# A change to a kernel

A Trainium2 kernel in raw Bass for eight cores. Each change is traced through the code before it is run; then its result is given, and at the end why.

## The inputs

From the reference program:

~~~python
D_MODEL = 2048
BATCH = 8
SEQ = 2048
DEPTH = 1
DEC_BATCH = 16
DEC_SEQ = 32
PAST_LEN = 2048
CHUNK = 64
D_M = D_MODEL // 2
H_M = 4
DH_M = D_M // H_M
D_H = D_MODEL // 2
DH_H = 128
H_H = D_H // DH_H
CONV_W = 4
D_FF = 4 * D_MODEL
EPS = 1e-6
kernel_name = "hybrid_mlstm_hgrn2_streaming_step"
def setup_inputs(seed: int = 0) -> dict:
    key = jax.random.key(seed)
    ks = jax.random.split(key, 24)
    _, n_in = _split_points()
    nrm = jax.random.normal
    b_if = jnp.concatenate([
        0.1 * nrm(ks[7], (DEPTH, H_M)),
        jnp.broadcast_to(jnp.linspace(3.0, 6.0, H_M), (DEPTH, H_M)) + 0.1 * nrm(ks[8], (DEPTH, H_M)),
    ], axis=-1)
    return {
        "x_prompt": nrm(ks[0], (BATCH, SEQ, D_MODEL), jnp.float32),
        "x_sample": nrm(ks[1], (DEC_BATCH, DEC_SEQ, D_MODEL), jnp.float32),
        "cache_mlstm_conv": nrm(ks[2], (DEPTH, DEC_BATCH, CONV_W - 1, 2 * D_M), jnp.float32),
        "state_mlstm_C": 0.3 * nrm(ks[3], (DEPTH, DEC_BATCH, H_M, DH_M, DH_M), jnp.float32),
        "state_mlstm_n": 0.3 * nrm(ks[4], (DEPTH, DEC_BATCH, H_M, DH_M), jnp.float32),
        "state_mlstm_m": 0.5 * nrm(ks[5], (DEPTH, DEC_BATCH, H_M), jnp.float32),
        "state_hgrn_S": 0.3 * nrm(ks[6], (DEPTH, DEC_BATCH, H_H, DH_H, DH_H), jnp.float32),
        "g_mix": 1.0 + 0.02 * nrm(ks[9], (DEPTH, D_MODEL)),
        "w_in": nrm(ks[10], (DEPTH, D_MODEL, n_in)) * D_MODEL ** -0.5,
        "b_if": b_if,
        "w_conv": nrm(ks[11], (DEPTH, CONV_W, 2 * D_M)) * CONV_W ** -0.5,
        "b_conv": 0.02 * nrm(ks[12], (DEPTH, 2 * D_M)),
        "g_mnorm": 1.0 + 0.02 * nrm(ks[13], (DEPTH, H_M, DH_M)),
        "g_hnorm": 1.0 + 0.02 * nrm(ks[14], (DEPTH, D_H)),
        "hgrn_lb_logits": 0.5 * nrm(ks[15], (DEPTH + 1, D_H)),
        "w_branch_a": nrm(ks[16], (DEPTH, D_M, D_MODEL)) * D_M ** -0.5,
        "w_branch_b": nrm(ks[17], (DEPTH, D_H, D_MODEL)) * D_H ** -0.5,
        "w_out": nrm(ks[18], (DEPTH, D_MODEL, D_MODEL)) * D_MODEL ** -0.5,
        "g_ffn": 1.0 + 0.02 * nrm(ks[19], (DEPTH, D_MODEL)),
        "w_ff1": nrm(ks[20], (DEPTH, D_MODEL, D_FF)) * D_MODEL ** -0.5,
        "w_ff2": nrm(ks[21], (DEPTH, D_FF, D_MODEL)) * D_FF ** -0.5,
        "g_final": 1.0 + 0.02 * nrm(ks[22], (D_MODEL,)),
    }
~~~

## The kernel

This version passes the check below. Parts that the changes do not touch are left out, as marked.

~~~python
import numpy as np
from contextlib import ExitStack
import concourse.bass as bass
import concourse.mybir as mybir
from concourse.bass_utils import run_bass_kernel_spmd
F32 = mybir.dt.float32
BF16 = mybir.dt.bfloat16
AF = mybir.ActivationFunctionType
ALU = mybir.AluOpType
D = 2048
NCORE = 8
SEQ = 2048
EPS = 1e-6
C_QK, C_V, C_OM, C_IF, C_FH, C_IH, C_QH, C_GH, C_GA, C_GB = 0, 2048, 3072, 4096, 4104, 5128, 6152, 7176, 8200, 10248
NPART = 4
NHALF = 6
PAGE = 256
U_K, U_Q, U_V, U_QH, U_IH, U_FH, U_OM, U_GH, U_P3, U_OUT, U_FF = 0, 2, 4, 6, 8, 10, 12, 14, 16, 28, 32
CO_ID, CO_MNEG, CO_M01, CO_SEL, CO_BM = 0, 128, 256, 384, 896
CW = 900
PO_GMIX, PO_GFFN, PO_GHN, PO_GMN, PO_WCONV, PO_BCONV, PO_LBL, PO_BIF = 0, 16, 32, 40, 48, 112, 128, 144
PW = 146
class Res:
    __slots__ = ("name", "lw", "rd", "excl")
    def __init__(self, name, excl=False):
        self.name = name
        self.lw = None
        self.rd = {}
        self.excl = excl
class Sched:
    def __init__(self, nc, es):
        self.nc = nc
        self.es = es
        self.eng = {"pe": nc.tensor, "act": nc.scalar, "dve": nc.vector, "pool": nc.gpsimd, "sp": nc.sync}
        self.sem = {}
        self.cnt = {}
        for e in ("pe", "act", "dve"):
            self.sem[e] = es.enter_context(nc.semaphore("sem_" + e))
            self.cnt[e] = 0
        self.seen = {e: {} for e in self.eng}
        self.dsem = {}
        self.dcnt = {}
    def _wait(self, e, tok):
        key, sem, val = tok
        if self.seen[e].get(key, 0) >= val:
            return
        self.eng[e].wait_ge(sem, val)
        self.seen[e][key] = val
    def _deps(self, e, reads, writes):
        deps = {}
        def add(tok):
            if tok is None:
                return
            key = tok[0]
            if key == e and e == "pe":
                return
            if key not in deps or deps[key][2] < tok[2]:
                deps[key] = tok
# ... lines 59 to 66 left out
    def _commit(self, tok, reads, writes):
        for r in reads:
            r.rd[tok[0]] = tok
        for r in writes:
            r.lw = tok
            r.rd = {}
    def op(self, e, fn, reads=(), writes=()):
        writes = list(writes) + [r for r in reads if r.excl]
        reads = [r for r in reads if not r.excl]
        self._deps(e, reads, writes)
        ins = fn()
        self.cnt[e] += 1
        ins.then_inc(self.sem[e], 1)
        tok = (e, self.sem[e], self.cnt[e])
        self._commit(tok, reads, writes)
        return tok
    def dma(self, q, semname, out, in_, reads=(), writes=()):
        if semname not in self.dsem:
            self.dsem[semname] = self.es.enter_context(self.nc.semaphore("dq_" + semname))
            self.dcnt[semname] = 0
        key = "dma_" + semname
        if self.dcnt[semname]:
            self._wait(q, (key, self.dsem[semname], self.dcnt[semname]))
        self._deps(q, reads, writes)
        ins = self.eng[q].dma_start(out=out, in_=in_)
        self.dcnt[semname] += 16
        ins.then_inc(self.dsem[semname], 16)
        tok = (key, self.dsem[semname], self.dcnt[semname])
        self._commit(tok, reads, writes)
        return tok
    def finish(self):
        toks = [(e, self.sem[e], self.cnt[e]) for e in ("pe", "act", "dve") if self.cnt[e] > 0]
        toks += [("dma_" + n, s, self.dcnt[n]) for n, s in self.dsem.items() if self.dcnt[n] > 0]
        for e in ("pe", "act", "dve", "sp"):
            for t in toks:
                if t[0] != e:
                    self._wait(e, t)
class Buf:
    def __init__(self, name, tensor, nbytes):
        self.t = tensor
        self.nbytes = nbytes
        self.pages = [Res(f"{name}.{i}") for i in range((nbytes + PAGE - 1) // PAGE)]
    def v(self, off, dt, *shape):
        return View(self, off, dt, shape)
# ... lines 111 to 132 left out
    def __getitem__(self, k):
        return self.ap[k]
    def p(self, i=None, j=None):
        if i is None:
            lo, hi = self.off, self.off + self.nb
        else:
            lo = self.off + i * self.step
            hi = self.off + (i + 1 if j is None else j) * self.step
        return self.buf.pages[lo // PAGE:(hi + PAGE - 1) // PAGE]
def build_program():
    nc = bass.Bass("TRN2", target_bir_lowering=False)
    es = ExitStack()
    dt_in = lambda name, shape: nc.dram_tensor(name, list(shape), F32, kind="ExternalInput").ap()
    dt_out = lambda name, shape: nc.dram_tensor(name, list(shape), F32, kind="ExternalOutput").ap()
# ... lines 147 to 149 left out
    cC = dt_in("cC", (2, 128, 2048))
    cn = dt_in("cn", (2, 128, 8))
    cm = dt_in("cm", (4, 2))
    cS = dt_in("cS", (2, 128, 1024))
# ... lines 154 to 161 left out
    o_C_p = dt_out("o_C_p", (128, 2048))
    o_n_p = dt_out("o_n_p", (128, 8))
    o_m_p = dt_out("o_m_p", (4, 1))
    o_S_p = dt_out("o_S_p", (128, 1024))
    o_conv_s = dt_out("o_conv_s", (128, 96))
    o_C_s = dt_out("o_C_s", (2, 128, 2048))
    o_n_s = dt_out("o_n_s", (2, 128, 8))
    o_m_s = dt_out("o_m_s", (4, 2))
    o_S_s = dt_out("o_S_s", (2, 128, 1024))
    es.enter_context(nc.allow_non_contiguous_dma(reason="blocked scratch layouts"))
    def buf(name, nbytes):
        return Buf(name, es.enter_context(nc.sbuf_tensor(name, [128, nbytes // 4], F32)), nbytes)
    def sb(name, dt, *shape):
        n = 4 if dt == F32 else 2
        for s in shape:
            n *= s
        return buf(name, (n + 3) // 4 * 4).v(0, dt, *shape)
    wslot = [sb(f"wslot{i}", BF16, 8, 512) for i in range(NHALF)]
    b_xt, b_uh, b_ht, b_hg, b_aa = buf("xt", 32768), buf("uh", 16384), buf("ht", 16384), buf("hg", 16384), buf("aa", 16384)
    b_rr = buf("rr", 30720)
    Cm = sb("Cm", F32, 4, 2, 256)
    Cbf = sb("Cbf", BF16, 4, 2, 256)
    Sm = sb("Sm", F32, 8, 128)
    Sbf = sb("Sbf", BF16, 8, 128)
    nm = sb("nm", F32, 4, 2)
# ... lines 187 to 202 left out
    ones5 = sb("ones5", BF16, 2)
    ones_f = sb("ones_f", F32, 128)
    wif = sb("wif", BF16, 16, 8)
    lb_t, oml_t, noml_t = sb("lb_t", F32, 8), sb("oml_t", F32, 8), sb("noml_t", F32, 8)
# ... lines 207 to 211 left out
    Pt0 = sb("Pt0", BF16, 4, 128)
    gtm = sb("gtm", F32, 4, 16)
    decb = sb("decb", F32, 4, 4)
    sm = sb("sm", F32, 8, 4)
    den_sb = sb("den_sb", F32, 8)
    ssq4 = sb("ssq4", F32, 5, 4)
    aref = sb("aref", F32, 3, 4)
    psb = [es.enter_context(nc.psum_tensor(f"psb{i}", [128, 512], F32)) for i in range(8)]
    PB = [[Res(f"psbank{b}", excl=True)] for b in range(8)]
    def PSF(bank, off, n, parts=128):
        return psb[bank][0:parts, off:off + n]
    def PSB(bank, off, n, parts=128):
        return psb[bank][0:parts, :].bitcast(BF16)[:, off:off + n]
    S = Sched(nc, es)
    act_e, dve_e, pe_e = nc.scalar, nc.vector, nc.tensor
    dres = {}
    def DR(*key):
        if key not in dres:
            dres[key] = Res(str(key))
        return [dres[key]]
    def ACT(out, in_, func, reads, writes, **kw):
        return S.op("act", lambda: act_e.activation(out=out, in_=in_, func=func, **kw), reads, writes)
    def ACOPY(out, in_, reads, writes):
        return S.op("act", lambda: act_e.copy(out=out, in_=in_), reads, writes)
    def VCOPY(out, in_, reads, writes):
        return S.op("dve", lambda: dve_e.tensor_copy(out=out, in_=in_), reads, writes)
    def TT(out, in0, in1, op, reads, writes):
        return S.op("dve", lambda: dve_e.tensor_tensor(out=out, in0=in0, in1=in1, op=op), reads, writes)
    def TS(out, in0, s1, s2, op0, op1, reads, writes):
        if op1 is None:
            return S.op("dve", lambda: dve_e.tensor_scalar(out=out, in0=in0, scalar1=s1, scalar2=None, op0=op0), reads, writes)
        return S.op("dve", lambda: dve_e.tensor_scalar(out=out, in0=in0, scalar1=s1, scalar2=s2, op0=op0, op1=op1), reads, writes)
    def STT(out, in0, scalar, in1, op0, op1, reads, writes):
        return S.op("dve", lambda: dve_e.scalar_tensor_tensor(out=out, in0=in0, scalar=scalar, in1=in1, op0=op0, op1=op1), reads, writes)
    def SCAN(out, d0, d1, init, op0, op1, reads, writes):
        return S.op("dve", lambda: dve_e.tensor_tensor_scan(out=out, data0=d0, data1=d1, initial=init, op0=op0, op1=op1), reads, writes)
    def MEMSET(ap, val, writes):
        return S.op("dve", lambda: dve_e.memset(ap, val), (), writes)
    def MM(groups, reads, writes):
        def fn():
            ins = None
            for out, pairs in groups:
                n = len(pairs)
                for i, (l, r) in enumerate(pairs):
                    ins = pe_e.matmul(out, lhsT=l, rhs=r, start=(i == 0), stop=(i == n - 1))
            return ins
        return S.op("pe", fn, reads, writes)
    def TR(items, reads, writes):
        def fn():
            ins = None
            for out, in_, ident in items:
                ins = pe_e.transpose(out=out, in_=in_, identity=ident)
            return ins
        return S.op("pe", fn, reads, writes)
    tiles = [dict(kind="p", id=t, LB=128, NB=4, TT=512) for t in range(4)]
    TS_ = dict(kind="s", id=4, LB=32, NB=2, TT=64)
    for T in tiles + [TS_]:
        t, LB, NB, TT_ = T["id"], T["LB"], T["NB"], T["TT"]
        dr = lambda n, shape, dt: nc.dram_tensor(f"{n}{t}", list(shape), dt, kind="Internal").ap()
        T["kS"], T["qS"], T["qhS"] = (dr(n, (NB, 128, 8, LB), BF16) for n in ("kS", "qS", "qhS"))
        T["vS"], T["iS"] = (dr(n, (TT_, 1024), BF16) for n in ("vS", "iS"))
        T["fS"] = dr("fS", (NB, 128, 8, LB), F32)
        T["gS"] = dr("gS", (4, 2, TT_), F32)
        if T["kind"] == "p" and t > 0:
            T["hS"] = dr("hS", (128, 16, 512), BF16)
        p = T["kind"] == "p"
        T["hm"] = b_hg.v(0, BF16, 8, 512) if p else hgs.buf.v(0, BF16, 8, 64)
        T["oh"] = b_hg.v(8192, BF16, 8, 512) if p else hgs.buf.v(1024, BF16, 8, 64)
        T["hT"] = (b_ht.v(0, BF16, 16, 512), b_xt.v(16384, BF16, 16, 512), b_xt.v(0, BF16, 16, 512), b_ht.v(0, BF16, 16, 512), hTs)[t]
    P12U = [("V", 0), ("K", 0), ("V", 1), ("K", 1), ("QH", 0), ("Q", 0), ("QH", 1), ("Q", 1), ("IH", 0), ("IH", 1), ("FH", 0), ("FH", 1)]
    UB = {"K": U_K, "Q": U_Q, "V": U_V, "QH": U_QH, "IH": U_IH, "FH": U_FH}
    u12 = lambda lo, hi: [UB[k] + u for k, u in P12U[lo:hi]]
    u3, u4, uf = list(range(12, 28)), list(range(28, 32)), list(range(32, 64))
    fill = [(0, 4), (4, 8), (8, 12)]
    order = u12(0, 12) * 3
    for t in range(4):
        order += u3 + u4 + (u12(*fill[t]) if t < 3 else []) + uf
    ws = {"issued": 0, "next": 0}
    def ws_take(ids):
        i = ws["next"]
        assert order[i:i + len(ids)] == list(ids), (i, order[i:i + len(ids)], ids)
        while ws["issued"] < min(2 * len(order), 2 * i + NHALF):
            h = ws["issued"]
            s = h % NHALF
            if h == 2:
                S._deps("pool", ws["gate"], ())
            S.dma("pool", f"w{s}", wslot[s][:].rearrange("p a b -> p (a b)"), wu[order[h // 2], :, (h % 2) * 4096:(h % 2 + 1) * 4096],
                  (), wslot[s].p())
            ws["issued"] += 1
        ws["next"] += len(ids)
        out = []
        for m in range(len(ids)):
            lo, hi = wslot[(2 * (i + m)) % NHALF], wslot[(2 * (i + m) + 1) % NHALF]
            out.append((lambda kc, c0, c1, lo=lo, hi=hi: (lo if kc < 8 else hi)[:, kc % 8, c0:c1], lo.p() + hi.p()))
        return out
    lanes = {"a": [], "n": []}
    bg = {"acc": 0.0, "rate": 1.0, "last": "n"}
    def pull(only=None):
        names = [only] if only else (["n", "a"] if bg["last"] == "a" else ["a", "n"])
        for nm_ in names:
            q = lanes[nm_]
            while q:
                try:
                    next(q[0])
                    bg["last"] = nm_
                    return True
                except StopIteration:
                    q.pop(0)
        return False
    def tick():
        bg["acc"] += bg["rate"]
        while bg["acc"] >= 1.0:
            bg["acc"] -= 1.0
            if not pull():
                bg["acc"] = 0.0
    def drain(only=None):
        while pull(only):
            pass
    dbank = {"i": 0}
    def nbank():
        dbank["i"] = (dbank["i"] + 1) % 4
        return dbank["i"]
    xb = {"i": 0}
    def xbank():
        xb["i"] = (xb["i"] + 1) % 4
        return 4 + xb["i"]
    def dense_fm(wt, j, src, r_src, n, kcs=range(16), kw0=0):
        w, r_w = wt
        bank = nbank()
        MM([(PSF(bank, 0, n), [(w(kw0 + i, j * 128, (j + 1) * 128), src[:, kc, 0:n]) for i, kc in enumerate(kcs)])], r_w + r_src, PB[bank])
        return bank
    def tb_pages(v, k0, k1, t0, m):
        if v.step != 1024 or m != 128:
            return v.p(k0, k1)
        return [v.buf.pages[(v.off + kc * 1024 + t0 * 2) // PAGE] for kc in range(k0, k1)]
    def dense_tm(wt, src, t0, m):
        w, r_w = wt
        bank = nbank()
        MM([(PSF(bank, 0, 512, m), [(src[:, kc, t0:t0 + m], w(kc, 0, 512)) for kc in range(16)])], r_w + tb_pages(src, 0, 16, t0, m), PB[bank])
        return bank
    def norm_block(xap, r_x, LB, xn, sc, gcol, dst, t0):
        r_s = ssq.p()
        sq = ssq[0:LB, sc:sc + 1]
        ACT(xn[0:LB, :], xap, AF.Square, r_x, xn.p() + r_s, accum_out=sq)
        ACT(sq, sq, AF.Ln, r_s + eps_t.p(), r_s, scale=1.0 / D, bias=eps_t[0:LB, :])
        ACT(sq, sq, AF.Exp, r_s, r_s, scale=-0.5)
        TS(xn[0:LB, :], xap, sq, None, ALU.mult, None, r_x + r_s, xn.p())
        yield
        for half in range(2):
            bank = xbank()
            TR([(PSB(bank, c8 * 128, LB), xn[0:LB, (half * 8 + c8) * 128:(half * 8 + c8 + 1) * 128], ident_b[0:LB, 0:LB]) for c8 in range(8)],
               xn.p() + ident_b.p(), PB[bank])
            gb = par[:, gcol + half * 8:gcol + half * 8 + 8].unsqueeze(2).broadcast_to([128, 8, LB])
            TT(dst[:, half * 8:half * 8 + 8, t0:t0 + LB], PSB(bank, 0, 1024).rearrange("p (a c) -> p a c", a=8)[:, :, 0:LB], gb, ALU.mult,
               PB[bank] + par.p(), tb_pages(dst, half * 8, half * 8 + 8, t0, LB))
            if half == 0:
                yield
        yield
    def norm1(T, xviews, xnviews, blocks=None):
        LB = T["LB"] if T["kind"] == "p" else 64
        nb = 4 if T["kind"] == "p" else 1
        src = xp[T["id"] * 512:(T["id"] + 1) * 512, :] if T["kind"] == "p" else xs
        n = len(xviews)
        def load(b):
            xv = xviews[b % n]
            S.dma("sp", f"xl{b % n}", xv[0:LB, :], src[b * LB:(b + 1) * LB, :], (), xv.p())
        for b in range(min(n, nb)):
            load(b)
        yield
        yield
        for b in range(nb):
            xv = xviews[b % n]
            dst, t0 = (T["hT"], b * LB) if blocks is None else (blocks[b % 2], 0)
            yield from norm_block(xv[0:LB, :], xv.p(), LB, xnviews[b % len(xnviews)], b, PO_GMIX, dst, t0)
            if blocks is not None:
                S.dma("sp", f"hs{b % 2}", T["hS"][:, :, b * LB:(b + 1) * LB], dst[:], dst.p(), DR("H", T["id"], b))
            if b + n < nb:
                load(b + n)
                yield
        if T["kind"] == "p" and blocks is None and T["id"] > 0:
            S.dma("sp", "hs0", T["hS"].rearrange("p a b -> p (a b)"), T["hT"][:].rearrange("p a b -> p (a b)"), T["hT"].p(),
                  sum((DR("H", T["id"], b) for b in range(4)), []))
    def hload(t):
        T = tiles[t]
        T["hT"] = b_ht.v(0, BF16, 16, 512)
        S.dma("sp", "hld", T["hT"][:].rearrange("p a b -> p (a b)"), T["hS"].rearrange("p a b -> p (a b)"),
              sum((DR("H", t, b) for b in range(4)), []), T["hT"].p())
    def p12(ctxs, lo, hi, cvbuf, cvoff, nst, pre=None):
        stg = {"i": 0}
        cv = {"i": 0}
        for (kind, u) in P12U[lo:hi]:
            (wt,) = ws_take([UB[kind] + u])
            for T in ctxs:
                p = T["kind"] == "p"
                LB, NB, n, tid = T["LB"], T["NB"], T["TT"], T["id"]
                hT, r_hT = T["hT"], T["hT"].p()
                base = b_aa if p else hgs.buf
                stoff = (lambda k: k * 4096) if p else (lambda k: k * 1024)
                if kind in ("K", "Q", "QH"):
                    stg["i"] = (stg["i"] + 1) % nst
                    st = base.v(stoff(stg["i"]), BF16, NB, 4, LB)
                    late = []
                    for j in range(4):
                        bank = dense_fm(wt, j, hT, r_hT, n)
                        ps = PSF(bank, 0, n)
                        dst = st[:, :, j, :]
                        if kind == "QH":
                            ACOPY(dst, ps.rearrange("p (a b) -> p a b", a=NB), PB[bank], st.p())
                        else:
                            cv["i"] ^= 1
                            ns, sl = (1, 512) if p else (2, 32)
                            o = cvoff + cv["i"] * 4112
                            pad, acc = cvbuf.v(o, F32, ns, sl + 3), cvbuf.v(o + 2064, F32, ns, sl)
                            sg = cvbuf.v(cvoff + 8224, F32, ns, sl) if cv["i"] else rq.buf.v(0, F32, ns, sl)
                            hist = hist_p if p else hist_s
                            c16 = u * 4 + j + (0 if kind == "Q" else 8)
# ... lines 428 to 431 left out
                            VCOPY(tl[:, c16, :, :], pad[:, :, sl:sl + 3], pad.p(), tl.p(c16))
                            ACT(acc[:], pad[:, :, 3:3 + sl], AF.Identity, pad.p() + par.p(), acc.p(), scale=wc(3),
                                bias=par[:, PO_BCONV + c16:PO_BCONV + c16 + 1])
                            for ii in (2, 1, 0):
                                STT(acc[:], pad[:, :, ii:ii + sl], wc(ii), acc[:], ALU.mult, ALU.add, pad.p() + acc.p() + par.p(), acc.p())
                            def fin(acc=acc, sg=sg, dst=dst):
                                ACT(sg[:], acc[:], AF.Sigmoid, acc.p(), sg.p())
                                sp_ = lambda v: v[:].rearrange("p a b -> p (a b)").rearrange("p (a b) -> p a b", a=NB)
                                STT(dst, sp_(acc), 1.0 if kind == "Q" else 1.0 / 16.0, sp_(sg), ALU.mult, ALU.mult, acc.p() + sg.p(), st.p())
                            if late:
                                late.pop()()
                            late.append(fin)
                        if p:
# ... lines 445 to 447 left out
                    dd = T[{"K": "kS", "Q": "qS", "QH": "qhS"}[kind]]
                    S.dma("sp", f"st{'p' if p else 's'}{stg['i']}", dd[:, :, u * 4:u * 4 + 4, :].rearrange("b p c l -> p b (c l)"),
                          st[:].rearrange("p b c l -> p b (c l)"), st.p(), DR(kind, tid, u))
                elif kind in ("V", "IH"):
                    stg["i"] = (stg["i"] + 1) % nst
                    mb, m = (4, 128) if p else (1, 64)
                    st = base.v(stoff(stg["i"]), BF16, mb, 512)
                    for b in range(mb):
                        if pre is not None and (kind, u) == P12U[0]:
                            pre(b)
                        bank = dense_tm(wt, hT, b * m, m)
                        ACOPY(st[0:m, b, :], PSF(bank, 0, 512, m), PB[bank], st.p(b))
                        if p:
                            tick()
                    dd = T["vS" if kind == "V" else "iS"]
                    S.dma("sp", f"st{'p' if p else 's'}{stg['i']}", dd[:, u * 512:(u + 1) * 512].rearrange("(b p) n -> p b n", p=m),
                          st[0:m, :, :], st.p(), DR(kind, tid, u))
                else:
                    for jp in range(2):
                        stg["i"] = (stg["i"] + 1) % nst
                        st = base.v(stoff(stg["i"]), F32, NB, 2, LB)
                        for jj in range(2):
                            bank = dense_fm(wt, jp * 2 + jj, hT, r_hT, n)
                            ACT(st[:, :, jj, :], PSF(bank, 0, n).rearrange("p (a b) -> p a b", a=NB), AF.Sigmoid, PB[bank], st.p())
                            if p:
                                tick()
                        c0 = u * 4 + jp * 2
                        S.dma("sp", f"st{'p' if p else 's'}{stg['i']}", T["fS"][:, :, c0:c0 + 2, :].rearrange("b p c l -> p b (c l)"),
                              st[:].rearrange("p b c l -> p b (c l)"), st.p(), DR("FH", tid, u * 2 + jp))
            if (kind, u) == ("Q", 1):
                for T in ctxs:
                    p = T["kind"] == "p"
                    n, tid, hT = T["TT"], T["id"], T["hT"]
                    g = (b_aa.v(12288, F32, 2, 512) if p else rq.buf.v(0, F32, 2, 64))
                    for gi in range(2):
                        bank = nbank()
                        MM([(PSF(bank, 0, n, 4), [(wif[:, kc, gi * 4:gi * 4 + 4], hT[:, kc, 0:n]) for kc in range(16)])], wif.p() + hT.p(), PB[bank])
                        ACT(g[0:4, gi, :], PSF(bank, 0, n, 4), AF.Identity, PB[bank] + par.p(), g.p(), bias=par[0:4, PO_BIF + gi:PO_BIF + gi + 1])
                    S.dma("sp", f"gst{T['kind']}", T["gS"], g[0:4, :, :], g.p(), DR("G", tid))
                    if p:
                        T["rm_ready"]()
    R_KIN = 0
    rm_in = lambda b, LB: (b_rr.v((b % 2) * 8192, BF16, 8, LB), b_rr.v((b % 2) * 8192 + 2048, BF16, 8, LB), b_rr.v((b % 2) * 8192 + 4096, BF16, 1024))
    def rh_in(b, LB):
        o = ((b + (LB == 32)) % 2) * 8192
        return b_rr.v(o, BF16, 8, LB), b_rr.v(o + 2048, BF16, 1024), b_rr.v(o + 4096, F32, 8, LB)
    R_NEGM, R_T = 14336, 16384
    def rm_gates(T):
        LB, NB, n, tid = T["LB"], T["NB"], T["TT"], T["id"]
        p = T["kind"] == "p"
        row = lambda i, k=1: b_rr.v(R_T + i * 2048, F32, k, n)
        gv = b_rr.v(R_T, F32, 2, n)
        r1 = lambda i: b_rr.v(R_T + 4096 + i * 2048, F32, n)
        negM = b_rr.v(R_NEGM, F32, n)
        t1, F_, G_, M_, e1 = r1(0), r1(1), r1(2), r1(3), r1(4)
        rexp = b_rr.v(6144, F32, 4, 4)
        S.dma("sp", "gin", gv[0:4, :, :], T["gS"], DR("G", tid), gv.p())
        q = slice(0, 4)
        yield
        yield
        yield
        ACT(t1[q, :], gv[q, 1, :], AF.Abs, gv.p(), t1.p())
        ACT(t1[q, :], t1[q, :], AF.Exp, t1.p(), t1.p(), scale=-1.0)
        ACT(t1[q, :], t1[q, :], AF.Ln, t1.p() + ones_f.p(), t1.p(), bias=ones_f[q, 0:1])
        yield
        TS(F_[q, :], gv[q, 1, :], 0.0, None, ALU.min, None, gv.p(), F_.p())
        TT(t1[q, :], F_[q, :], t1[q, :], ALU.subtract, F_.p() + t1.p(), t1.p())
        yield
        if p:
            SCAN(F_[q, :], ones_f[q, 0:1].broadcast_to([4, n]), t1[q, :], 0.0, ALU.mult, ALU.add, ones_f.p() + t1.p(), F_.p())
        else:
            SCAN(F_[q, :], segs[q, 0:n], t1[q, :], 0.0, ALU.mult, ALU.add, segs.p() + t1.p(), F_.p())
# ... lines 520 to 522 left out
        else:
            for b in range(NB):
                cs = slice(b * LB, (b + 1) * LB)
                SCAN(M_[q, cs], G_[q, cs], G_[q, cs], m_ins[q, b:b + 1], ALU.max, ALU.max, G_.p() + m_ins.p(), M_.p())
        yield
        TS(negM[q, :], M_[q, :], -1.0, None, ALU.mult, None, M_.p(), negM.p())
        for b in range(NB):
            cs = slice(b * LB, (b + 1) * LB)
            if p:
# ... lines 532 to 559 left out
    def rm_load(T, b):
        LB, tid = T["LB"], T["id"]
        kin, qin, vin = rm_in(b, LB)
        S.dma("sp", f"kin{b % 2}", kin[:].rearrange("p c l -> p (c l)"), T["kS"][b].rearrange("p c l -> p (c l)"), DR("K", tid, 0) + DR("K", tid, 1), kin.p())
        S.dma("sp", f"qin{b % 2}", qin[:].rearrange("p c l -> p (c l)"), T["qS"][b].rearrange("p c l -> p (c l)"), DR("Q", tid, 0) + DR("Q", tid, 1), qin.p())
        S.dma("sp", f"vin{b % 2}", vin[0:LB, :], T["vS"][b * LB:(b + 1) * LB, :], DR("V", tid, 0) + DR("V", tid, 1), vin.p())
    def rm_block(T, b):
        LB, tid = T["LB"], T["id"]
        l = slice(0, LB)
# ... lines 569 to 642 left out
    def rh_load(T, b):
        LB, tid = T["LB"], T["id"]
        qh, iin, fin = rh_in(b, LB)
        S.dma("sp", f"qhin{b % 2}", qh[:].rearrange("p c l -> p (c l)"), T["qhS"][b].rearrange("p c l -> p (c l)"), DR("QH", tid, 0) + DR("QH", tid, 1), qh.p())
        S.dma("sp", f"iin{b % 2}", iin[0:LB, :], T["iS"][b * LB:(b + 1) * LB, :], DR("IH", tid, 0) + DR("IH", tid, 1), iin.p())
        S.dma("sp", f"fin{b % 2}", fin[:].rearrange("p c l -> p (c l)"), T["fS"][b].rearrange("p c l -> p (c l)"),
              sum((DR("FH", tid, i) for i in range(4)), []), fin.p())
    def rh_block(T, b):
        LB = T["LB"]
        l = slice(0, LB)
        MID = LB // 2 - 1
# ... lines 654 to 661 left out
        for u in range(2):
# ... lines 663 to 715 left out
            ACOPY(fu, o4, PB[6], r_f)
            for jj in range(4):
                j = j0 + jj
                STT(Sm[:, j, :], Sm[:, j, :], aref[:, 2, jj:jj + 1], PSF(7, jj * 128, 128), ALU.mult, ALU.add, Sm.p(j) + aref.p() + PB[7], Sm.p(j))
            S.op("dve", lambda: dve_e.tensor_reduce(out=ss[:, u, :], in_=e_[:].rearrange("p a b -> p b a"), axis=mybir.AxisListType.X, op=ALU.add),
                 e_.p(), ss.p(u))
            ACOPY(Sbf[:, j0:j0 + 4, :], Sm[:, j0:j0 + 4, :], Sm.p(j0, j0 + 4), Sbf.p(j0, j0 + 4))
            yield
        if T.get("sp"):
            yield
        MM([(PSF(5, 0, LB), [(ones_f[:, :], ss[:, 0, :]), (ones_f[:, :], ss[:, 1, :])])], ones_f.p() + ss.p(), PB[5])
        rs = b_rr.v(R_T + 13312, F32, LB)
        ACT(rs[:], PSF(5, 0, LB), AF.Ln, PB[5] + eps_t.p(), rs.p(), scale=1.0 / 1024.0, bias=eps_t[:, :])
        ACT(rs[:], rs[:], AF.Exp, rs.p(), rs.p(), scale=-0.5)
        for u in range(2):
            TT(T["oh"][:, 4 * u:4 * u + 4, b * LB:(b + 1) * LB], fin[:, 4 * u:4 * u + 4, :], rs[:].unsqueeze(1).broadcast_to([128, 4, LB]), ALU.mult,
               fin.p(4 * u, 4 * u + 4) + rs.p(), T["oh"].p(4 * u, 4 * u + 4))
        yield
    def rec_p(T):
        rm_load(T, 0)
        yield from rm_gates(T)
        for b in range(T["NB"]):
            if b + 1 < T["NB"]:
                rm_load(T, b + 1)
            elif T.get("rh_ok"):
                rh_load(T, 0)
            ok = T.get("rh_ok")
            yield from rm_block(T, b)
        while not T.get("rh_ok"):
            yield
        if not ok:
            rh_load(T, 0)
        for b in range(T["NB"]):
            if b + 1 < T["NB"]:
                rh_load(T, b + 1)
            yield from rh_block(T, b)
        if T["id"] == 3:
            S.dma("sp", "oCp", o_C_p, Cm[:].rearrange("p a b c -> p (a b c)"), Cm.p(), ())
            S.dma("sp", "onp", o_n_p, nm[:].rearrange("p a b -> p (a b)"), nm.p(), ())
            S.dma("sp", "oSp", o_S_p, Sm[:].rearrange("p a b -> p (a b)"), Sm.p(), ())
            S.dma("sp", "omp", o_m_p, m_in[0:4, 0:1], m_in.p(), ())
            S.dma("sp", "ocp", o_conv_p, hist_p[:].rearrange("p a b c -> p (a b c)"), hist_p.p(), ())
    def rec_s(T):
        yield from rm_gates(T)
        for b in range(T["NB"]):
            S.dma("sp", "Cin", Cm[:].rearrange("p a b c -> p (a b c)"), cC[b], (), Cm.p())
            S.dma("sp", "nin", nm[:].rearrange("p a b -> p (a b)"), cn[b], (), nm.p())
            S.dma("sp", "Sin", Sm[:].rearrange("p a b -> p (a b)"), cS[b], (), Sm.p())
            rm_load(T, b)
            rh_load(T, b)
            for _ in range(6):
                yield
            for h in range(4):
                ACOPY(Cbf[:, h, :, :], Cm[:, h, :, :], Cm.p(h), Cbf.p(h))
            ACOPY(nbf[:], nm[:], nm.p(), nbf.p())
            ACOPY(Sbf[:], Sm[:], Sm.p(), Sbf.p())
            yield
            yield from rm_block(T, b)
            yield from rh_block(T, b)
            S.dma("sp", "oCs", o_C_s[b], Cm[:].rearrange("p a b c -> p (a b c)"), Cm.p(), ())
            S.dma("sp", "ons", o_n_s[b], nm[:].rearrange("p a b -> p (a b)"), nm.p(), ())
            S.dma("sp", "oSs", o_S_s[b], Sm[:].rearrange("p a b -> p (a b)"), Sm.p(), ())
        S.dma("sp", "oms", o_m_s, m_out[0:4, 0:2], m_out.p(), ())
        S.dma("sp", "ocs", o_conv_s, tail_s[:].rearrange("p a b c -> p (a b c)"), tail_s.p(), ())
    def ctx_of(T):
        if T["kind"] == "p":
            return dict(T=T, n=512, LB=128, NB=4, x=b_xt.v(0, F32, 4, 2048), uT=b_uh.v(0, BF16, 16, 512), h2=b_uh.v(0, BF16, 16, 512),
                        aT=b_aa.v(0, BF16, 16, 512), sab=b_aa.v(0, F32, 8, 512), sg=b_rr.v(0, F32, 2, 512), tmp=b_rr.v(4096, F32, 2, 512),
                        src=xp[T["id"] * 512:(T["id"] + 1) * 512, :], dst=yp[T["id"] * 512:(T["id"] + 1) * 512, :], k=[0])
        return dict(T=T, n=64, LB=64, NB=1, x=b_rr.v(8192, F32, 1, 2048), uT=b_rr.v(16384, BF16, 16, 64), h2=b_rr.v(18432, BF16, 16, 64),
                    aT=b_rr.v(20480, BF16, 16, 64), sab=b_rr.v(22528, F32, 8, 64), sg=b_rr.v(24576, F32, 2, 64), tmp=b_rr.v(25088, F32, 2, 64),
                    src=xs, dst=ys, k=[0])
    def p3(ctxs, hook):
        for i, (kind, u) in enumerate((("OM", 0), ("OM", 1), ("GH", 0), ("GH", 1))):
            (wt,) = ws_take([U_OM + i])
            hook(i)
            for c in ctxs:
                T, n, sg, tmp = c["T"], c["n"], c["sg"], c["tmp"]
                for j in range(4):
                    bank = dense_fm(wt, j, T["hT"], T["hT"].p(), n)
                    ps = PSF(bank, 0, n)
                    c["k"][0] ^= 1
                    k, ch = c["k"][0], u * 4 + j
                    ACT(sg[:, k, :], ps, AF.Sigmoid, PB[bank], sg.p(k))
                    if kind == "OM":
                        STT(T["hm"][:, ch, :], T["hm"][:, ch, :], par[:, PO_GMN + ch:PO_GMN + ch + 1], sg[:, k, :], ALU.mult, ALU.mult,
                            T["hm"].p(ch) + par.p() + sg.p(k), T["hm"].p(ch))
                    else:
                        TT(tmp[:, k, :], ps, sg[:, k, :], ALU.mult, PB[bank] + sg.p(k), tmp.p(k))
                        STT(T["oh"][:, ch, :], T["oh"][:, ch, :], par[:, PO_GHN + ch:PO_GHN + ch + 1], tmp[:, k, :], ALU.mult, ALU.mult,
                            T["oh"].p(ch) + par.p() + tmp.p(k), T["oh"].p(ch))
                    if T["kind"] == "p":
                        tick()
        for q in range(4):
# ... lines 810 to 820 left out
            for c in ctxs:
                T, n, sab, tmp, uT = c["T"], c["n"], c["sab"], c["tmp"], c["uT"]
                for j in range(4):
# ... lines 824 to 828 left out
                    if T["kind"] == "p":
                        tick()
    def tm_add(c, wt, nb, b, src, junk=None):
        LB, x = c["LB"], c["x"]
        bank = dense_tm(wt, src, b * LB, LB)
        xa = x[0:LB, b, nb * 512:(nb + 1) * 512]
        px = x.buf.v(x.off + b * 8192 + nb * 2048, F32, 512).p()
        TT(xa, PSF(bank, 0, 512, LB), xa, ALU.add, PB[bank] + px, px)
        if junk is not None:
            k4 = b if c["T"]["kind"] == "p" else 4
            ACT(junk[0:LB, 0:512], xa, AF.Square, px, junk.p() + ssq4.p(), accum_out=ssq4[0:LB, k4, nb:nb + 1])
    def tm_units(ctxs, ids, key, last, done=None, junk=None):
        for nb in range(2 if last else 4):
            (wt,) = ws_take([ids[nb]])
            for c in ctxs:
                for b in range(c["NB"]):
                    tm_add(c, wt, nb, b, c[key], junk)
                    if c["T"]["kind"] == "p":
                        tick()
        if last:
            wts = ws_take(ids[2:4])
            for c in ctxs:
                for b in range(c["NB"]):
                    for nb in (2, 3):
                        tm_add(c, wts[nb - 2], nb, b, c[key], junk)
                        if c["T"]["kind"] == "p":
                            tick()
                    if done is not None:
                        done(c, b)
    def xload(c, b):
        LB = c["LB"]
        S.dma("sp", f"xr{c['T']['kind']}{b}", c["x"][0:LB, b, :], c["src"][b * LB:(b + 1) * LB, :], (), c["x"].p(b))
    def norm2(c, b):
        LB = c["LB"]
        xn = b_aa.v(8192 + (b % 2) * 4096, BF16, 2048)
        sc = 8 + b if c["T"]["kind"] == "p" else 12
        yield from norm_block(c["x"][0:LB, b, :], c["x"].p(b), LB, xn, sc, PO_GFFN, c["h2"], b * LB)
    def ff(ctxs, done, junk=None):
        for part in range(NPART):
            base = U_FF + part * 8
            for i in range(4):
                (wt,) = ws_take([base + i])
                for c in ctxs:
                    n, aT = c["n"], c["aT"]
                    if c["T"]["kind"] == "s" and part == 0 and i == 0:
                        drain("n")
                    for j in range(4):
                        bank = dense_fm(wt, j, c["h2"], c["h2"].p(), n)
                        ps = PSF(bank, 0, n)
                        ACT(rq[:, 0:n], ps, AF.Relu, PB[bank], rq.p())
                        ACT(aT[:, i * 4 + j, :], rq[:, 0:n], AF.Square, rq.p(), aT.p(i * 4 + j))
                        if c["T"]["kind"] == "p":
                            tick()
            tm_units(ctxs, list(range(base + 4, base + 8)), "aT", part == NPART - 1, done, junk if part == NPART - 1 else None)
    def final_norm(c, b, gf, junk, chunk=False):
        LB, sc = c["LB"], (4 + b if c["T"]["kind"] == "p" else 13)
        k4 = b if c["T"]["kind"] == "p" else 4
        xbp, r_x, r_s = c["x"][0:LB, b, :], c["x"].p(b), ssq.p()
        sq = ssq[0:LB, sc:sc + 1]
        while lanes["a"] and not chunk:
            yield
        if chunk:
# ... lines 891 to 894 left out
        ACT(sq, sq, AF.Exp, r_s, r_s, scale=-0.5)
# ... lines 896 to 905 left out
    x0v = [b_xt.v(0, F32, 2048), b_xt.v(8192, F32, 2048), b_rr.v(0, F32, 2048), b_rr.v(8192, F32, 2048)]
# ... lines 907 to 917 left out
    def pre0(b):
# ... lines 919 to 926 left out
        MEMSET(hist_p[:], 0.0, hist_p.p())
        MEMSET(ones_f[:], 1.0, ones_f.p())
        MEMSET(ones5[:], 1.0, ones5.p())
        MEMSET(segm[:], 1.0, segm.p())
# ... lines 931 to 939 left out
        TT(oml_t[:], par[:, PO_LBL:PO_LBL + 8], par[:, PO_LBL + 8:PO_LBL + 16], ALU.subtract, par.p(), oml_t.p())
        ACT(lb_t[:], oml_t[:], AF.Sigmoid, oml_t.p(), lb_t.p())
        TS(oml_t[:], lb_t[:], -1.0, 1.0, ALU.mult, ALU.add, lb_t.p(), oml_t.p())
        TS(noml_t[:], oml_t[:], -1.0, None, ALU.mult, None, oml_t.p(), noml_t.p())
        S.dma("sp", "cconv", hist_s[:].rearrange("p a b c -> p (a b c)"), cconv, (), hist_s.p())
        S.dma("sp", "cm", m_ins[0:4, 0:2], cm, (), m_ins.p())
        lanes["a"].append(init_states())
        lanes["n"].append(norm1(tiles[1], [b_rr.v(0, F32, 2048), b_rr.v(8192, F32, 2048)], [b_rr.v(16384, BF16, 2048), b_rr.v(20480, BF16, 2048)]))
    def init_states():
        for v in (Cbf, nbf, nm, m_in, Cm, Sbf, Sm, Pt0):
            MEMSET(v[:], 0.0, v.p())
            yield
    def start_rec(T):
        lanes["a"].append(rec_p(T))
    for T in tiles + [TS_]:
        T["rm_ready"] = lambda: None
    for t in (1, 2):
        tiles[t]["sp"] = True
    tiles[0]["rm_ready"] = lambda: start_rec(tiles[0])
    p12([tiles[0]], 0, 12, b_uh, 0, 3, pre0)
    tiles[0]["rh_ok"] = True
    drain("n")
    lanes["n"].append(norm1(tiles[2], [b_hg.v(8192, F32, 2048)], [b_uh.v(12288, BF16, 2048)]))
    p12([tiles[1]], 0, 12, b_uh, 0, 3)
    drain("n")
    p12([tiles[2]], 0, 12, b_uh, 0, 3)
    drain()
    gfv, junkv = b_rr.v(8192, F32, 2048), b_rr.v(16384, BF16, 2048)
    def load_gf(v):
        S.dma("sp", "gf", v[:], gfin_d.partition_broadcast(128), (), v.p())
    def gf_gen():
        load_gf(gfv)
        yield
    for t in range(4):
        T = tiles[t]
        ctxs = [ctx_of(T)] + ([ctx_of(TS_)] if t == 3 else [])
        c0 = ctxs[0]
        def hook(i):
            if i in (2, 4, 7, 10):
                if i == 2:
                    drain("n")
                xload(c0, (2, 4, 7, 10).index(i))
            if i == 5 and t == 3:
                xload(ctxs[1], 0)
            if i == 0 and t == 0:
                bl = [b_rr.v(20480, BF16, 16, 128), b_rr.v(24576, BF16, 16, 128)]
                lanes["a"].append(norm1(tiles[3], [b_rr.v(8192, F32, 2048)], [b_rr.v(16384, BF16, 2048)], bl))
                lanes["a"].append(norm1(TS_, [b_rr.v(8192, F32, 2048)], [b_rr.v(16384, BF16, 2048)]))
        p3(ctxs, hook)
        drain()
        if t < 3:
            hload(3)
        if t == 2:
            tiles[3]["rh_ok"] = False
            lanes["a"].append(rec_p(tiles[3]))
            lanes["a"].append(rec_s(TS_))
        tm_units(ctxs, u4, "uT", True, lambda c, b: lanes["n"].append(norm2(c, b)))
        if t < 3:
            p12([tiles[3], TS_], fill[t][0], fill[t][1], b_rr, 0, 2)
        if t < 2:
            hload(t + 1)
            tiles[t + 1]["rh_ok"] = True
            lanes["a"].append(rec_p(tiles[t + 1]))
        tiles[3]["rh_ok"] = True
        if t < 3:
            drain("n")
            lanes["a"].append(gf_gen())
            ff(ctxs, lambda c, b: lanes["n"].append(final_norm(c, b, gfv, junkv)))
            drain("a")
        else:
            for _ in range(16):
# ... lines 1011 to 1013 left out
            def fin(c, b):
                for _ in final_norm(c, b, gf, junk, True):
                    pass
            ff(ctxs, fin, junk)
    S.finish()
    assert ws["next"] == len(order)
    es.close()
    return nc
def _consts():
    c = np.zeros((128, CW), np.float32)
    c[:, CO_ID:CO_ID + 128] = np.eye(128, dtype=np.float32)
    s = np.arange(128)[:, None]
    l = np.arange(128)[None, :]
    c[:, CO_MNEG:CO_MNEG + 128] = np.where(s <= l, 0.0, -30000.0)
    c[:, CO_M01:CO_M01 + 128] = (s <= l).astype(np.float32)
    for h in range(4):
        c[h, CO_SEL + h * 128:CO_SEL + (h + 1) * 128] = 1.0
        c[h, CO_BM + h] = 1.0
    return c
# ... lines 1033 to 1050 left out
_NC_CACHE = {}
def kernel(x_prompt, x_sample, cache_mlstm_conv, state_mlstm_C, state_mlstm_n, state_mlstm_m, state_hgrn_S,
# ... lines 1053 to 1093 left out
    C_ = lambda a, n: a.reshape(n, 128, 4, 2, 256).transpose(0, 2, 4, 3, 1).reshape(1, n, 4, 256, 256)
    n_ = lambda a, n: a.reshape(n, 128, 4, 2).transpose(0, 2, 3, 1).reshape(1, n, 4, 256)
    S_ = lambda a, n: a.reshape(n, 128, 8, 128).transpose(0, 2, 1, 3).reshape(1, n, 8, 128, 128)
# ... lines 1097 to 1107 left out
~~~

## The check

Each version is built for the chip and then run in the instruction-level simulator with its race detector on. The run must end, and the outputs must be finite and agree with the reference within bounds. A version can fail by a data race, a semaphore race, a deadlock, NaN or inf, wrong values, a read of memory that it has not written, or a refusal by the build. The simulator fills memory that was never written with NaN and refuses most reads of bytes that still belong to an earlier tile. The race detector takes semaphore waits and drains, with what follows from them, as order. Queue order serves between TensorE's matmuls and transposes, except in the row-tile case below; on another engine it does not order a compute instruction's write after an earlier compute instruction's read, whatever the distance. It also counts as data races, when nothing orders them, two engines on one PSUM bank and 32-partition quadrant, reads included; two matmuls from different row tiles of one tiling mode into one bank and quadrant; and two Pool instructions in which different Q7 cores both read or both write the same 16 partitions, the cores being counted from each operand's start partition. A wait on an engine's compute instruction covers its earlier compute instructions. Most reads of SBUF or PSUM bytes last written under another tensor's name are refused, padding included.

## Change 1, to the kernel above

~~~diff
--- before.py
+++ after.py
@@ -215,6 +215,7 @@
     sm = sb("sm", F32, 8, 4)
     den_sb = sb("den_sb", F32, 8)
     ssq4 = sb("ssq4", F32, 5, 4)
+    rexp = sb("rexp", F32, 4, 4)
     aref = sb("aref", F32, 3, 4)
     psb = [es.enter_context(nc.psum_tensor(f"psb{i}", [128, 512], F32)) for i in range(8)]
     PB = [[Res(f"psbank{b}", excl=True)] for b in range(8)]
@@ -282,7 +283,7 @@
     UB = {"K": U_K, "Q": U_Q, "V": U_V, "QH": U_QH, "IH": U_IH, "FH": U_FH}
     u12 = lambda lo, hi: [UB[k] + u for k, u in P12U[lo:hi]]
     u3, u4, uf = list(range(12, 28)), list(range(28, 32)), list(range(32, 64))
-    fill = [(0, 4), (4, 8), (8, 12)]
+    fill = [(0, 5), (5, 9), (9, 12)]
     order = u12(0, 12) * 3
     for t in range(4):
         order += u3 + u4 + (u12(*fill[t]) if t < 3 else []) + uf
@@ -349,6 +350,10 @@
         bank = nbank()
         MM([(PSF(bank, 0, 512, m), [(src[:, kc, t0:t0 + m], w(kc, 0, 512)) for kc in range(16)])], r_w + tb_pages(src, 0, 16, t0, m), PB[bank])
         return bank
+    def sigm(out, in_, r_in, tmp, r_out):
+        ACT(tmp, in_, AF.Exp, r_in, r_out, scale=-1.0)
+        ACT(tmp, tmp, AF.Ln, r_out + ones_f.p(), r_out, bias=ones_f[:, 0:1])
+        ACT(out, tmp, AF.Exp, r_out, r_out, scale=-1.0)
     def norm_block(xap, r_x, LB, xn, sc, gcol, dst, t0):
         r_s = ssq.p()
         sq = ssq[0:LB, sc:sc + 1]
@@ -377,8 +382,8 @@
             S.dma("sp", f"xl{b % n}", xv[0:LB, :], src[b * LB:(b + 1) * LB, :], (), xv.p())
         for b in range(min(n, nb)):
             load(b)
-        yield
-        yield
+        for _ in range(4):
+            yield
         for b in range(nb):
             xv = xviews[b % n]
             dst, t0 = (T["hT"], b * LB) if blocks is None else (blocks[b % 2], 0)
@@ -387,7 +392,10 @@
                 S.dma("sp", f"hs{b % 2}", T["hS"][:, :, b * LB:(b + 1) * LB], dst[:], dst.p(), DR("H", T["id"], b))
             if b + n < nb:
                 load(b + n)
-                yield
+                if n == 1:
+                    yield
+                    yield
+                    yield
         if T["kind"] == "p" and blocks is None and T["id"] > 0:
             S.dma("sp", "hs0", T["hS"].rearrange("p a b -> p (a b)"), T["hT"][:].rearrange("p a b -> p (a b)"), T["hT"].p(),
                   sum((DR("H", T["id"], b) for b in range(4)), []))
@@ -396,17 +404,19 @@
         T["hT"] = b_ht.v(0, BF16, 16, 512)
         S.dma("sp", "hld", T["hT"][:].rearrange("p a b -> p (a b)"), T["hS"].rearrange("p a b -> p (a b)"),
               sum((DR("H", t, b) for b in range(4)), []), T["hT"].p())
-    def p12(ctxs, lo, hi, cvbuf, cvoff, nst, pre=None):
+    def p12(ctxs, lo, hi, cvbuf, cvoff, nst, pre=None, at=None):
         stg = {"i": 0}
         cv = {"i": 0}
-        for (kind, u) in P12U[lo:hi]:
+        for ui, (kind, u) in enumerate(P12U[lo:hi]):
+            if at is not None and ui in at:
+                at[ui]()
             (wt,) = ws_take([UB[kind] + u])
             for T in ctxs:
                 p = T["kind"] == "p"
                 LB, NB, n, tid = T["LB"], T["NB"], T["TT"], T["id"]
                 hT, r_hT = T["hT"], T["hT"].p()
                 base = b_aa if p else hgs.buf
-                stoff = (lambda k: k * 4096) if p else (lambda k: k * 1024)
+                stoff = (lambda k: k * 4096) if p else (lambda k: (k % 2) * 1024)
                 if kind in ("K", "Q", "QH"):
                     stg["i"] = (stg["i"] + 1) % nst
                     st = base.v(stoff(stg["i"]), BF16, NB, 4, LB)
@@ -435,7 +445,7 @@
                             for ii in (2, 1, 0):
                                 STT(acc[:], pad[:, :, ii:ii + sl], wc(ii), acc[:], ALU.mult, ALU.add, pad.p() + acc.p() + par.p(), acc.p())
                             def fin(acc=acc, sg=sg, dst=dst):
-                                ACT(sg[:], acc[:], AF.Sigmoid, acc.p(), sg.p())
+                                sigm(sg[:], acc[:], acc.p(), sg[:], sg.p())
                                 sp_ = lambda v: v[:].rearrange("p a b -> p (a b)").rearrange("p (a b) -> p a b", a=NB)
                                 STT(dst, sp_(acc), 1.0 if kind == "Q" else 1.0 / 16.0, sp_(sg), ALU.mult, ALU.mult, acc.p() + sg.p(), st.p())
                             if late:
@@ -468,7 +478,7 @@
                         st = base.v(stoff(stg["i"]), F32, NB, 2, LB)
                         for jj in range(2):
                             bank = dense_fm(wt, jp * 2 + jj, hT, r_hT, n)
-                            ACT(st[:, :, jj, :], PSF(bank, 0, n).rearrange("p (a b) -> p a b", a=NB), AF.Sigmoid, PB[bank], st.p())
+                            sigm(st[:, :, jj, :], PSF(bank, 0, n).rearrange("p (a b) -> p a b", a=NB), PB[bank], st[:, :, jj, :], st.p())
                             if p:
                                 tick()
                         c0 = u * 4 + jp * 2
@@ -487,9 +497,12 @@
                     if p:
                         T["rm_ready"]()
     R_KIN = 0
-    rm_in = lambda b, LB: (b_rr.v((b % 2) * 8192, BF16, 8, LB), b_rr.v((b % 2) * 8192 + 2048, BF16, 8, LB), b_rr.v((b % 2) * 8192 + 4096, BF16, 1024))
+    rm_in = lambda b, LB: (b_rr.v(b * 7168, BF16, 8, LB), b_rr.v(b * 7168 + 512, BF16, 8, LB), b_rr.v(b * 7168 + 1024, BF16, 1024)) if LB == 32 else (b_rr.v((b % 2) * 8192, BF16, 8, LB), b_rr.v((b % 2) * 8192 + 2048, BF16, 8, LB), b_rr.v((b % 2) * 8192 + 4096, BF16, 1024))
     def rh_in(b, LB):
-        o = ((b + (LB == 32)) % 2) * 8192
+        o = (b % 2) * 8192
+        if LB == 32:
+            o = b * 7168
+            return b_rr.v(o + 3072, BF16, 8, LB), b_rr.v(o + 3584, BF16, 1024), b_rr.v(o + 5632, F32, 8, LB)
         return b_rr.v(o, BF16, 8, LB), b_rr.v(o + 2048, BF16, 1024), b_rr.v(o + 4096, F32, 8, LB)
     R_NEGM, R_T = 14336, 16384
     def rm_gates(T):
@@ -500,7 +513,6 @@
         r1 = lambda i: b_rr.v(R_T + 4096 + i * 2048, F32, n)
         negM = b_rr.v(R_NEGM, F32, n)
         t1, F_, G_, M_, e1 = r1(0), r1(1), r1(2), r1(3), r1(4)
-        rexp = b_rr.v(6144, F32, 4, 4)
         S.dma("sp", "gin", gv[0:4, :, :], T["gS"], DR("G", tid), gv.p())
         q = slice(0, 4)
         yield
@@ -741,6 +753,8 @@
                 rh_load(T, 0)
             ok = T.get("rh_ok")
             yield from rm_block(T, b)
+        if T["id"] == 3:
+            c_io((o_C_p, o_n_p), 0)
         while not T.get("rh_ok"):
             yield
         if not ok:
@@ -750,31 +764,34 @@
                 rh_load(T, b + 1)
             yield from rh_block(T, b)
         if T["id"] == 3:
-            S.dma("sp", "oCp", o_C_p, Cm[:].rearrange("p a b c -> p (a b c)"), Cm.p(), ())
-            S.dma("sp", "onp", o_n_p, nm[:].rearrange("p a b -> p (a b)"), nm.p(), ())
-            S.dma("sp", "oSp", o_S_p, Sm[:].rearrange("p a b -> p (a b)"), Sm.p(), ())
+            s_io(o_S_p, 0)
             S.dma("sp", "omp", o_m_p, m_in[0:4, 0:1], m_in.p(), ())
             S.dma("sp", "ocp", o_conv_p, hist_p[:].rearrange("p a b c -> p (a b c)"), hist_p.p(), ())
+    def c_io(out, src):
+        if out is not None:
+            S.dma("sp", "oC", out[0], Cm[:].rearrange("p a b c -> p (a b c)"), Cm.p(), ())
+            S.dma("sp", "on", out[1], nm[:].rearrange("p a b -> p (a b)"), nm.p(), ())
+        if src is not None:
+            S.dma("sp", "Cin", Cm[:].rearrange("p a b c -> p (a b c)"), cC[src], (), Cm.p())
+            S.dma("sp", "nin", nm[:].rearrange("p a b -> p (a b)"), cn[src], (), nm.p())
+    def s_io(out, src):
+        S.dma("sp", "oS", out, Sm[:].rearrange("p a b -> p (a b)"), Sm.p(), ())
+        if src is not None:
+            S.dma("sp", "Sin", Sm[:].rearrange("p a b -> p (a b)"), cS[src], (), Sm.p())
     def rec_s(T):
-        yield from rm_gates(T)
-        for b in range(T["NB"]):
-            S.dma("sp", "Cin", Cm[:].rearrange("p a b c -> p (a b c)"), cC[b], (), Cm.p())
-            S.dma("sp", "nin", nm[:].rearrange("p a b -> p (a b)"), cn[b], (), nm.p())
-            S.dma("sp", "Sin", Sm[:].rearrange("p a b -> p (a b)"), cS[b], (), Sm.p())
+        for b in range(2):
             rm_load(T, b)
             rh_load(T, b)
-            for _ in range(6):
-                yield
+        yield from rm_gates(T)
+        for b in range(2):
             for h in range(4):
                 ACOPY(Cbf[:, h, :, :], Cm[:, h, :, :], Cm.p(h), Cbf.p(h))
             ACOPY(nbf[:], nm[:], nm.p(), nbf.p())
+            yield from rm_block(T, b)
+            c_io((o_C_s[b], o_n_s[b]), 1 if b == 0 else None)
             ACOPY(Sbf[:], Sm[:], Sm.p(), Sbf.p())
-            yield
-            yield from rm_block(T, b)
             yield from rh_block(T, b)
-            S.dma("sp", "oCs", o_C_s[b], Cm[:].rearrange("p a b c -> p (a b c)"), Cm.p(), ())
-            S.dma("sp", "ons", o_n_s[b], nm[:].rearrange("p a b -> p (a b)"), nm.p(), ())
-            S.dma("sp", "oSs", o_S_s[b], Sm[:].rearrange("p a b -> p (a b)"), Sm.p(), ())
+            s_io(o_S_s[b], 1 if b == 0 else None)
         S.dma("sp", "oms", o_m_s, m_out[0:4, 0:2], m_out.p(), ())
         S.dma("sp", "ocs", o_conv_s, tail_s[:].rearrange("p a b c -> p (a b c)"), tail_s.p(), ())
     def ctx_of(T):
@@ -860,7 +877,8 @@
         S.dma("sp", f"xr{c['T']['kind']}{b}", c["x"][0:LB, b, :], c["src"][b * LB:(b + 1) * LB, :], (), c["x"].p(b))
     def norm2(c, b):
         LB = c["LB"]
-        xn = b_aa.v(8192 + (b % 2) * 4096, BF16, 2048)
+        t = c["T"]["id"]
+        xn = b_rr.v(20480 + (b % 2) * 4096, BF16, 2048) if t < 2 else b_aa.v(12288 - (b % 2) * (4096 if t > 2 else 0), BF16, 2048)
         sc = 8 + b if c["T"]["kind"] == "p" else 12
         yield from norm_block(c["x"][0:LB, b, :], c["x"].p(b), LB, xn, sc, PO_GFFN, c["h2"], b * LB)
     def ff(ctxs, done, junk=None):
@@ -944,7 +962,6 @@
         S.dma("sp", "cconv", hist_s[:].rearrange("p a b c -> p (a b c)"), cconv, (), hist_s.p())
         S.dma("sp", "cm", m_ins[0:4, 0:2], cm, (), m_ins.p())
         lanes["a"].append(init_states())
-        lanes["n"].append(norm1(tiles[1], [b_rr.v(0, F32, 2048), b_rr.v(8192, F32, 2048)], [b_rr.v(16384, BF16, 2048), b_rr.v(20480, BF16, 2048)]))
     def init_states():
         for v in (Cbf, nbf, nm, m_in, Cm, Sbf, Sm, Pt0):
             MEMSET(v[:], 0.0, v.p())
@@ -956,7 +973,8 @@
     for t in (1, 2):
         tiles[t]["sp"] = True
     tiles[0]["rm_ready"] = lambda: start_rec(tiles[0])
-    p12([tiles[0]], 0, 12, b_uh, 0, 3, pre0)
+    at0 = {3: lambda: lanes["n"].append(norm1(tiles[1], x0v[0:2], [b_uh.v(12288, BF16, 2048)]))}
+    p12([tiles[0]], 0, 12, b_uh, 0, 3, pre0, at0)
     tiles[0]["rh_ok"] = True
     drain("n")
     lanes["n"].append(norm1(tiles[2], [b_hg.v(8192, F32, 2048)], [b_uh.v(12288, BF16, 2048)]))
@@ -975,10 +993,10 @@
         ctxs = [ctx_of(T)] + ([ctx_of(TS_)] if t == 3 else [])
         c0 = ctxs[0]
         def hook(i):
-            if i in (2, 4, 7, 10):
-                if i == 2:
-                    drain("n")
-                xload(c0, (2, 4, 7, 10).index(i))
+            if i == 2:
+                drain("n")
+            if i in (4, 7, 10, 13):
+                xload(c0, (4, 7, 10, 13).index(i))
             if i == 5 and t == 3:
                 xload(ctxs[1], 0)
             if i == 0 and t == 0:
@@ -995,7 +1013,7 @@
             lanes["a"].append(rec_s(TS_))
         tm_units(ctxs, u4, "uT", True, lambda c, b: lanes["n"].append(norm2(c, b)))
         if t < 3:
-            p12([tiles[3], TS_], fill[t][0], fill[t][1], b_rr, 0, 2)
+            p12([tiles[3], TS_], fill[t][0], fill[t][1], b_rr, 0, 3)
         if t < 2:
             hload(t + 1)
             tiles[t + 1]["rh_ok"] = True
~~~

### Trace

1. Hunks in order.
- `rexp = sb("rexp", F32, 4, 4)`: a new 64-byte buffer.
- `fill` becomes (0,5), (5,9), (9,12); weight order follows it.
- `sigm`: three ACT calls through Exp, Ln, Exp, with bias `ones_f`.
- `norm1`: 4 yields at the start; 3 after a reload when n is 1, none when n is 2.
- `p12`: `at` hook; sample staging offset is `(k % 2) * 1024`; `sigm` replaces Sigmoid in conv and FH.
- `rm_in`/`rh_in`: for LB 32, packed at `b * 7168` in `b_rr`.
- `rm_gates`: local `rexp` removed.
- `rec_p`, `c_io`, `s_io`, `rec_s`: state stores and loads regrouped.
- `norm2`: `xn` in `b_rr` 20480+ for t<2, otherwise in `b_aa`.
- norm1 of tile 1 moves to unit 3 of p12, with `x0v[0:2]` and `b_uh` 12288.
- Hook loads at 4, 7, 10, 13; fill p12 gets nst 3.

2. Does the weight order still agree? Units 0 to 11 are V0 K0 V1 K1 QH0 Q0 QH1 Q1 IH0 IH1 FH0 FH1. Both `order` and the call use `fill[t]`, so the assertion holds, and the last assert counts the same 12. At t=2, `rec_p(tiles[3])` needs K, V, Q and G. Q1 (index 7) lies in (5,9), done at t=1. fill[2] is IH1, FH0, FH1, none of them a conv unit, so the conv scratch at `b_rr` 0..10272 is never used beside rec_p(3).

3. `sigm` operands: the conv call passes `sg[:], acc[:], acc.p(), sg[:], sg.p()`, matching (out, in_, r_in, tmp, r_out). The FH call reads PSUM with `PB[bank]` and writes fp32 SBUF. `ones_f` is memset in `pre0`, which runs in V0, ahead of K0. Each in-place ACT names r_out as both read and write, and `_deps` skips only `key == e and e == "pe"`, so ACT waits on itself. Values: exp(-x) of a moderate gate is finite, and 1/(1+e^-x) is the sigmoid. The formula is sound.

4. Staging with nst 3. `stg["i"]` advances once per context: tile 3 gets 1, sample 2, tile 3 gets 0, sample 1, tile 3 gets 2, sample 0. Tile bytes reach 3*4096 = 12288, and `g` starts at 12288, so they stay apart. Sample offsets are 0, 1024, 0; the largest view is V's 1024 bytes, ending at 2048, where `oh` also ends. Semaphores sts0 and sts2 share bytes, but a new write to `st` waits on the store's read token through the pages. Each semaphore is waited in full before its next DMA by `if self.dcnt[semname]`.

5. Does `norm2` collide with anything live? At t<2, `xn` spans `b_rr` 20480..28672 within 30720. The preceding `drain()` empties both lanes, conv uses 0..10272, and rec_p(t+1) is appended after p12 with `drain("n")` before any tick. At t=2 `xn` is `b_aa` 12288..16384; staging ends at 12288 and fill[2] has no `g`. `aT` is written only after `drain("n")`. At t=3 the sample's `xn` is at 12288, and before the sample's drain only `aT` channels 0..3 (0..4096) are written. The 16-pull loop's body is left out. The regions are disjoint.

6. Packed sample inputs. k 0..512, q 512..1024, v 1024..3072, qh 3072..3584, i 3584..5632, f 5632..6656; b=1 adds 7168 and ends at 13824, below `R_NEGM` 14336. All offsets are multiples of 256. Old `rexp` at 6144 would have met f, but it moved. Could block scratch of `rm_block` lie under b=1's data? Its lines are left out. For a prompt tile, slots 0..6144 and 8192..14336 both hold loads during `rm_block`, and rh data fills 0..8192 beside the last one, so printed uses leave no scratch there.

7. Does `rec_s` start too early? Its loads read the FH stores of tid 4. rec_p(3) holds lane "a" at `while not T.get("rh_ok")`, set True only after the t=2 p12. So every DR token exists when rec_s issues. Sp waits only on tokens issued earlier, so no cycle arises.

8. State handoff. After rm_block(3) of tile 3, `c_io((o_C_p, o_n_p), 0)` stores Cm and nm, then loads `cC[0]`; the load waits on the store's `rd` token. The printed parts of rh_block use Sm only. `s_io(o_S_p, 0)` comes after all rh blocks. In rec_s: Cbf copied from Cm, rm_block(0), store, load cC[1]; Sbf copied before rh_block(0), then store and load cS[1]. At b=1 the source is None. Each copy waits on the load's `lw`. The handoff gives the right state to each batch.

9. `rexp` in its own tensor: who writes it before the first read? The deciding lines (532 to 559) are left out. Partitions 4..127 would be unwritten if read; the gates print only `q = slice(0, 4)` accesses. Name and shape are unchanged, and 64 bytes is small growth.

10. norm1 of tile 1: x in `b_xt` 0..16384, `hT` at 16384.., `xn` at `b_uh` 12288..16384, conv ending at 10272. x0v's tile 0 data is consumed in V0's `pre0`. Pulls: 4 + 4*3 = 16, at 4 ticks a unit, so it ends around unit 6; `drain("n")` closes it regardless.

11. The riskier interleave: norm1 of tile 2 loads x into `b_hg` 8192, where tile 0's `oh` will be written. Its blocks formerly began at pulls 3, 7, 11, 15; now at 5, 11, 17, 23. rec_p(0) has 16 pulls from units 8..11, and with alternating lanes about 39 at the last x read, against 31 before. Would the first `oh` write come by pull 39? That takes rm_gates, four whole rm_blocks and an rh_block with its two `u` halves. Yield counts in rm_block are left out; gates print at least 6. Five or more yields a block suffice, plausible for 74 lines of per-head work. No printed line shows an overlap.

12. Hook: xload at 13 is 4+3*3, the same spacing as 4, 7, 10; whether `hook(13)` is called sits in left-out lines. `drain("n")` at i=2 still precedes every xload. Lane "a" is empty there for t>0, so `final_norm` cannot spin.

13. Weighing: no certain fault appears. The riskiest new access is norm1 of tile 2 in `b_hg` beside rec_p(0), closed only by pull counts; next is the packed sample load, closed by `b_rr.v(b * 7168, ...)` ending at 13824. The forecast is a pass, with wrong values from step 11 as the leading alternative.

Verdict before the run: it passes the check (chance of passing: 83 in 100).

### Result

The version passed the check. It also gave the right result on a Trainium2 chip.

## Why change 1 passed

A near version produced NaN or inf:

~~~text
NonfiniteError: dt.float32@rr_set+3584:[[7680, 128], [1, 32]]_acted has 91 nan elements, 2.2216796875%
~~~

From that version to this one:

~~~diff
--- before.py
+++ after.py
@@ -498,8 +498,9 @@
                         T["rm_ready"]()
     R_KIN = 0
-    rm_in = lambda b, LB: (b_rr.v(b * 8192, BF16, 8, LB), b_rr.v(b * 8192 + 512, BF16, 8, LB), b_rr.v(b * 8192 + 1024, BF16, 1024)) if LB == 32 else (b_rr.v((b % 2) * 8192, BF16, 8, LB), b_rr.v((b % 2) * 8192 + 2048, BF16, 8, LB), b_rr.v((b % 2) * 8192 + 4096, BF16, 1024))
+    rm_in = lambda b, LB: (b_rr.v(b * 7168, BF16, 8, LB), b_rr.v(b * 7168 + 512, BF16, 8, LB), b_rr.v(b * 7168 + 1024, BF16, 1024)) if LB == 32 else (b_rr.v((b % 2) * 8192, BF16, 8, LB), b_rr.v((b % 2) * 8192 + 2048, BF16, 8, LB), b_rr.v((b % 2) * 8192 + 4096, BF16, 1024))
     def rh_in(b, LB):
         o = (b % 2) * 8192
         if LB == 32:
+            o = b * 7168
             return b_rr.v(o + 3072, BF16, 8, LB), b_rr.v(o + 3584, BF16, 1024), b_rr.v(o + 5632, F32, 8, LB)
         return b_rr.v(o, BF16, 8, LB), b_rr.v(o + 2048, BF16, 1024), b_rr.v(o + 4096, F32, 8, LB)
~~~

The easiest place to break is the new early load. `rec_s` now issues `rm_load` and `rh_load` for both sample blocks before `rm_gates(T)`, so block 1's inputs must survive the gate scratch in `b_rr`. In this version `o = b * 7168` puts block 1's forget gates at 7168 + 5632 = 12800, and their 1024 bytes end at 13824. `R_NEGM` is 14336, so `negM` and everything from `R_T` up lie clear of them.

The near version used 8192 as the stride. Its gates for block 1 ran from 13824 to 14848, over `negM`, which for 64 columns takes 14336 to 14592. The message's offset `rr_set+3584` counts fp32 elements: 14336 bytes, exactly `negM`'s start and channel 4 of those gates. Its row of 7680 elements is the 30720 bytes of `b_rr`. The 91 NaN elements of 128 × 32 fit in the 4 × 32 that `negM` overwrites on partitions 0 to 3. Likely a logarithm of a negative `negM` value gave the NaN; that line of `rh_block` is left out.

The page tracking of `Sched` orders such accesses but does not keep the earlier data. That rule comes from the code. In the kernel before the change `rh_load(T, b)` came after `rm_gates`. The message shows no race report.

The trace in hindsight. The forecast was right. Step 6 decided it: the packed inputs end at 13824, below 14336, which is the margin the near version lacked. Step 13 ranked this second, behind the `b_hg` interleave.

Step 4 is false where it says `stg["i"]` "advances once per context": in the FH branch it advances twice, once per `jp`. The slots stay within 0 to 2, so its conclusion holds.

Step 11 rested on left-out yield counts and "plausible" work per block; the pass settles that doubt for this version's schedule only. Its claim that five yields a block suffice does not follow from its own counts: 6 gate yields, four blocks of 5 and the two printed yields of `rh_block` before its `oh` write put that write at pull 29, short of 39, so the margin needs more yields in the left-out lines. Steps 6, 9 and 12 also leaned on left-out lines of `rm_block`, the gates and `p3`, and the pass showed no fault there.

To carry over. When loads are moved ahead of a phase that uses scratch in the same buffer, add up each prefetched view to its last byte and compare it with the start of that scratch, since page tracking orders an overwrite without preserving the data.
